# A change to a kernel

A Trainium2 kernel in Tile. Each change is traced through the code before it is run; then its result is given, and at the end why.

## The inputs

From the reference program:

~~~python
D_MODEL = 1024
BATCH = 1
SEQ = 1024
DEPTH = 2
N_MIXERS = 2
CONV_EXPAND = 2
CONV_WIDTH = D_MODEL * CONV_EXPAND
CONV_K = 3
HEAD_DIM = 64
HEADS_PER_GROUP = D_MODEL // HEAD_DIM
DILATED_GROUPS = ((128, 1), (512, 4), (2048, 16))
N_GROUPS = len(DILATED_GROUPS)
ATTN_WIDTH = HEADS_PER_GROUP * HEAD_DIM
QKV_COLS = N_GROUPS * 3 * ATTN_WIDTH
BLOCK = 128
N_BUCKETS = 32
MAX_DISTANCE = 2048
EPS = 1e-6
N_CONV_LAYERS = (DEPTH + 1) // 2
N_ATTN_LAYERS = DEPTH // 2
kernel_name = "hybrid_shortconv_dilated_attn_trunk"
_drawn_inputs = setup_inputs
def setup_inputs(seed: int = 0) -> dict:
    key = jax.random.key(seed)
    ks = jax.random.split(key, 12)
    f32 = jnp.float32
    nc, na = N_CONV_LAYERS, N_ATTN_LAYERS
    x = jax.random.normal(ks[0], (BATCH, SEQ, D_MODEL), f32)
    conv_norm = 1.0 + 0.1 * jax.random.normal(ks[1], (nc, D_MODEL), f32)
    conv_w_in = jax.random.normal(ks[2], (nc, D_MODEL, 4 * CONV_WIDTH), f32) * D_MODEL ** -0.5
    conv_w = jax.random.normal(ks[3], (nc, CONV_K, CONV_WIDTH), f32) * CONV_K ** -0.5
    conv_w_out = jax.random.normal(ks[4], (nc, CONV_WIDTH, D_MODEL), f32) * CONV_WIDTH ** -0.5
    attn_norm = 1.0 + 0.1 * jax.random.normal(ks[5], (na, D_MODEL), f32)
    attn_w_in = jax.random.normal(ks[6], (na, D_MODEL, QKV_COLS + ATTN_WIDTH), f32) * D_MODEL ** -0.5
    attn_q_gain = 1.0 + 0.1 * jax.random.normal(ks[7], (na, N_GROUPS, HEAD_DIM), f32)
    attn_k_gain = 1.0 + 0.1 * jax.random.normal(ks[8], (na, N_GROUPS, HEAD_DIM), f32)
    attn_w_out = jax.random.normal(ks[9], (na, ATTN_WIDTH, D_MODEL), f32) * ATTN_WIDTH ** -0.5
    rel_bias = 0.5 * jax.random.normal(ks[10], (N_BUCKETS, N_GROUPS * HEADS_PER_GROUP), f32)
    return {"x": x, "conv_norm": conv_norm, "conv_w_in": conv_w_in, "conv_w": conv_w,
            "conv_w_out": conv_w_out, "attn_norm": attn_norm, "attn_w_in": attn_w_in,
            "attn_q_gain": attn_q_gain, "attn_k_gain": attn_k_gain, "attn_w_out": attn_w_out,
            "rel_bias": rel_bias}
def setup_inputs(seed=0):
    import zlib
    import numpy as np
    out = dict(_drawn_inputs(seed))
    spreads = {}
    factors = {'attn_norm': 4.017, 'attn_q_gain': 8.0, 'attn_k_gain': 8.0}
    for name, (base, spread) in spreads.items():
        noise = np.random.default_rng([zlib.crc32(name.encode()), seed]).standard_normal(out[name].shape)
        drawn = base * np.exp(spread * noise) if base else spread * noise
        out[name] = __import__('jax').numpy.asarray(drawn.astype(out[name].dtype))
    for name, factor in factors.items():
        out[name] = (out[name] * factor).astype(out[name].dtype)
    return out
~~~

## The kernel

This version passes the check below. Parts that the changes do not touch are left out, as marked.

~~~python
import math
from contextlib import ExitStack
import numpy as np
import concourse.bass as bass
import concourse.tile as tile
from concourse import mybir
from concourse._compat import with_exitstack
F32 = mybir.dt.float32
F32R = mybir.dt.float32r
I32 = mybir.dt.int32
AF = mybir.ActivationFunctionType
OP = mybir.AluOpType
AX = mybir.AxisListType
PSUM = bass.MemoryType.PSUM
DRAM = bass.MemoryType.DRAM
P = 128
D = 1024
S = 1024
KT = D // P
HALF = 512
E = 2048
NE = E // P
H = 16
HP = H // 2
G = 3
EPS = 1e-6
NEG = -1.0e30
@with_exitstack
def trunk(ctx: ExitStack, tc: tile.TileContext, a, out):
    nc = tc.nc
    consts = ctx.enter_context(tc.tile_pool(name="consts", bufs=1))
    dram = ctx.enter_context(tc.tile_pool(name="dram", bufs=1, space=DRAM))
    pp = ctx.enter_context(tc.tile_pool(name="pp", bufs=3, space=PSUM))
    even = ctx.enter_context(tc.tile_pool(name="even", bufs=1, side="right"))
    nc.gpsimd.memset(even.tile([P, 8], F32, name="even"), 0.0)
    def const(name, shape):
        t = consts.tile(shape, F32, name=name)
        nc.gpsimd.dma_start(t, a[name])
        return t
    def load_w(src, n=1024, parts=1):
        w = {}
        list(load_parts(w, 0, src, parts, n))
        return w[0]
    def load_parts(w, k, src, parts, n=1024):
        lo = wp.tile([P, 1024], F32R, name="wlo", tag="wlo", bufs=3)[:, :n]
        hi = wp.tile([P, 1024], F32R, name="whi", tag="whi", bufs=3)[:, :n]
        raw = wp.tile([P, 1024], F32, name="wraw", tag="wraw", bufs=2)[:, :n]
        w[k] = hi, lo
        for c in range(parts):
            cs = slice(c * n // parts, (c + 1) * n // parts)
            nc.sync.dma_start(raw[:, cs], src[:, cs])
            nc.scalar.activation(hi[:, cs], raw[:, cs], AF.Copy)
            nc.vector.tensor_tensor(lo[:, cs], raw[:, cs], hi[:, cs].bitcast(F32), op=OP.subtract)
            yield
    def rsqrt(pool, src, n, name, y=None):
        if y is None:
            y = pool.tile([P, n], F32, name=name, tag=name)
        t = pool.tile([P, n], F32, name=name + "t", tag=name + "t")
        nc.vector.tensor_scalar(y.bitcast(I32), src.bitcast(I32), -0.5, 1597463007.0, op0=OP.mult, op1=OP.add)
        for _ in range(3):
            nc.vector.tensor_tensor(t, y, y, op=OP.mult)
            nc.vector.scalar_tensor_tensor(t, t, -0.5, src, op0=OP.mult, op1=OP.mult)
            nc.vector.scalar_tensor_tensor(y, t, 1.5, y, op0=OP.add, op1=OP.mult)
        return y
    g1 = consts.tile([P, KT], F32, name="conv_norm")
    nc.sync.dma_start(g1, a["conv_norm"])
    ident = const("ident", [P, P])
    ones = consts.tile([P, 1], F32, name="ones")
    nc.gpsimd.memset(ones, 1.0)
    ms2 = consts.tile([P, 8], F32, name="ms2")
    rtok = consts.tile([P, 8], F32, name="rtok")
    er2 = consts.tile([P, 32], F32, name="er2")
    sqacc = consts.tile([P, S], F32, name="sqacc")
    def mean_square(pool, acc, ps, n, view):
        for j in range(n):
            nc.tensor.matmul(ps[:, j:j + 1], view(acc, j), ones, start=True, stop=True)
    def stats(hf, pool, tmp):
        h4 = slice(4 * hf, 4 * hf + 4)
        ps = pool.tile([P, HALF], F32, name="pp", tag="pp")
        mean_square(tmp, sqacc, ps, 4, lambda t, j: t[:, hf * HALF + j * P:hf * HALF + (j + 1) * P])
        nc.vector.tensor_scalar(ms2[:, h4], ps[:, :4], 1.0 / D, EPS, op0=OP.mult, op1=OP.add)
        rsqrt(tmp, ms2[:, h4], 4, "rt", rtok[:, h4])
    def spread(hf, pool, tmp):
        cs = slice(hf * HALF, hf * HALF + HALF)
        for src in (rtok, ms2):
            pb = pool.tile([P, HALF], F32, name="pp", tag="pp")
# ... lines 87 to 89 left out
            if src is rtok:
                nc.scalar.activation(R1[:, cs], pb, AF.Copy)
            else:
                mt = tmp.tile([P, HALF], F32, name="tmp", tag="tmp", bufs=3 if hf else 1)
# ... lines 94 to 97 left out
    x1d = dram.tile([KT, P, S], F32, name="x1d")
    vecd = dram.tile([G, H, 512], F32, name="vecd")
    sk0 = dram.tile([H, P * 385], F32, name="sk0")
    sk1 = dram.tile([H, P * 385], F32, name="sk1")
    sk2 = dram.tile([H, P * 257], F32, name="sk2")
    yd = dram.tile([HP, P, S], F32, name="yd")
    nld = dram.tile([HP, S, 2, 4], F32, name="nld")
    fd = dram.tile([HP, G, 2, S], F32, name="fd")
    ydc = dram.tile([2, NE, P, HALF], F32, name="ydc")
    with tc.tile_pool(name="wq", bufs=1) as wq, tc.tile_pool(name="sl", bufs=1) as sl, \
            tc.tile_pool(name="rp", bufs=1, side="right") as rp, tc.tile_pool(name="cps", bufs=4, space=PSUM) as cps, \
            tc.tile_pool(name="cst", bufs=1, space=PSUM) as cst:
        R = rp.tile([P, S], F32, name="R")
        R2 = sqacc
        B = {}
        def block(tag):
            return sl.tile([P, 4, 2, HALF], F32R, name=tag, tag=tag)
        def ftile():
            t = cp.tile([P, HALF], F32, name="f", tag="f", bufs=15)
            return t
        def raw_w(src, parts=1):
            t = wq.tile([P, 1024], F32, name="wr", tag="wr", bufs=2)
            for c in range(parts):
                cs = slice(c * 1024 // parts, (c + 1) * 1024 // parts)
                nc.sync.dma_start(t[:, cs], src[:, cs])
            return t
        def split_w(src):
            t = wq.tile([P, 2, HALF], F32R, name="ws", tag="ws", bufs=8)
            nc.scalar.activation(t[:, 0], src, AF.Copy)
            nc.vector.tensor_tensor(t[:, 1], src, t[:, 0].bitcast(F32), op=OP.subtract)
            return t
        def load_x(hf):
            cs = slice(hf * HALF, hf * HALF + HALF)
            for kt in range(KT):
                xt = ftile()
                if kt % 4 == 0:
                    B[kt // 4, hf] = block(("b11", "b21", "b12", "b22")[2 * hf + kt // 4])
                if hf == kt == 0:
                    r0 = raw_w(a["conv_w_in"][0, 0], 2)
                    W[0] = [split_w(r0[:, :HALF])]
                nc.sync.dma_start(xt, a["x"][hf, kt])
                hi, lo = (B[kt // 4, hf][:, kt % 4, i] for i in range(2))
                nc.scalar.activation(hi, xt, AF.Copy, scale=g1[:, kt:kt + 1])
                nc.vector.scalar_tensor_tensor(lo, xt, g1[:, kt:kt + 1], hi.bitcast(F32), op0=OP.mult,
                                               op1=OP.subtract)
                if hf == kt == 0:
                    W[0].append(split_w(r0[:, HALF:]))
                if kt == 0:
                    nc.scalar.activation(sqacc[:, cs], xt, AF.Square)
                else:
                    nc.scalar.activation(xt, xt, AF.Square)
                    nc.gpsimd.tensor_tensor(sqacc[:, cs], sqacc[:, cs], xt, op=OP.add)
        def mixed(T):
            for i in range(4):
                v = {}
                for c in ((0, 0), (0, 1), (1, 1), (1, 0)):
                    v[c] = ftile()
                    nc.gpsimd.tensor_tensor(v[c], B[c][:, i, 0].bitcast(F32), B[c][:, i, 1].bitcast(F32), op=OP.add)
                a11, a12, a22, a21 = (v[c] for c in ((0, 0), (0, 1), (1, 1), (1, 0)))
                nc.vector.tensor_tensor(a11, a12, a11, op=OP.subtract)
                nc.vector.tensor_tensor(a12, a22, a12, op=OP.subtract)
                nc.vector.tensor_tensor(a22, a22, a11, op=OP.subtract)
                nc.vector.tensor_tensor(a21, a21, a22, op=OP.subtract)
                for n, t in ((2, a22), (1, a11), (3, a12), (4, a21)):
                    if i == 0:
                        T[n] = block(("t1", "t2", "t3", "b12")[n - 1])
                    nc.scalar.activation(T[n][:, i, 0], t, AF.Copy)
                    nc.vector.tensor_tensor(T[n][:, i, 1], t, T[n][:, i, 0].bitcast(F32), op=OP.subtract)
                yield
        rts = {}
        def row_stats(hf):
            cs = slice(hf * HALF, hf * HALF + HALF)
            ps = cst.tile([P, HALF], F32, name="st", tag="st")
            mean_square(cp, sqacc, ps, 4, lambda t, j: t[:, hf * HALF + j * P:hf * HALF + (j + 1) * P])
            ms = cp.tile([P, 4], F32, name="ms", tag="ms")
            nc.vector.tensor_scalar(ms, ps[:, :4], 1.0 / D, EPS, op0=OP.mult, op1=OP.add)
            rts[hf] = rsqrt(cp, ms, 4, "rt")
        def row_spread(hf):
            cs = slice(hf * HALF, hf * HALF + HALF)
            rt = rts[hf]
            pb = cst.tile([P, HALF], F32, name="st", tag="st")
            for j in range(4):
                nc.tensor.transpose(pb[:, j * P:(j + 1) * P], rt[:, j:j + 1].to_broadcast([P, P]), ident)
            nc.scalar.activation(R[:, cs], pb, AF.Copy)
            nc.scalar.activation(R2[:, cs], R[:, cs], AF.Square)
        cw = const("conv_w", [P, NE, 3])
        g2 = const("attn_norm", [P, KT])
        def tables(v):
            if v == 0:
                nc.gpsimd.dma_start(rel[:32], a["rel_bias"])
                nc.gpsimd.memset(rel[32:33], NEG)
            oh = ftile()[:33]
            nc.gpsimd.dma_start(oh, a["onehot"][v])
            def use():
                pv = cst.tile([P, HALF], F32, name="st", tag="st")
                nc.tensor.matmul(pv[:H], rel[:, v * H:(v + 1) * H], oh, start=True, stop=True)
                vs = ftile()[:H]
                nc.scalar.activation(vs, pv[:H], AF.Copy)
                nc.gpsimd.dma_start(vecd[v], vs)
            return use
        def skew(v, h0):
            sk, w = ((sk0, 384), (sk1, 384), (sk2, 256))[v]
            nc.gpsimd.dma_start(sk[h0:h0 + 4].rearrange("h (i m) -> i h m", m=w + 1)[:, :, :w],
                                vecd[v, h0:h0 + 4][None, :, :w].to_broadcast([P, 4, w]))
        with tc.tile_pool(name="cp", bufs=2, side="right") as cp, \
                tc.manual_schedule(engines={mybir.EngineType.PE}):
            rel = cp.tile([33, G * H], F32, name="rel", tag="rel", bufs=1)
            VB, US, TS, SZ = {}, {}, {}, {}
            def half(hf):
                return slice(hf * HALF, hf * HALF + HALF)
            def vb_of(e):
                if e not in VB:
                    VB[e] = cp.tile([P, 2 + S], F32, name="vb", tag="vb")
                    nc.gpsimd.memset(VB[e][:, 0:2], 0.0)
                return VB[e]
            def gate_z(e, hf, z):
                nc.scalar.activation(z, z, AF.Silu)
                nc.gpsimd.tensor_tensor(z, z, R[:, half(hf)], op=OP.mult)
                SZ[e, hf] = z
            def taps(e, hf):
                t = ftile()
                o, vb = hf * HALF, VB[e]
                nc.scalar.activation(t, vb[:, o:o + HALF], AF.Copy, scale=cw[:, e, 0:1])
                nc.vector.scalar_tensor_tensor(t, vb[:, o + 1:o + 1 + HALF], cw[:, e, 1:2], t, op0=OP.mult, op1=OP.add)
                nc.vector.scalar_tensor_tensor(t, vb[:, o + 2:o + 2 + HALF], cw[:, e, 2:3], t, op0=OP.mult, op1=OP.add)
                TS[e, hf] = t
            def close(e, hf, b):
                t = TS[e, hf]
                nc.vector.tensor_tensor(t, b, t, op=OP.mult)
                nc.gpsimd.tensor_tensor(t, t, SZ[e, hf], op=OP.mult)
                nc.gpsimd.dma_start(ydc[hf, e], t)
            W = {}
            def products(k, hf, pool=cps):
                ps = pool.tile([P, HALF], F32, name="pp", tag="pp")
                for kt in range(KT):
                    w, b = W[k][kt // 4], B[kt // 4, hf]
                    ws = slice(kt % 4 * P, kt % 4 * P + P)
                    nc.tensor.matmul(ps, w[:, 0, ws], b[:, kt % 4, 0], start=(kt == 0), stop=False)
                    nc.tensor.matmul(ps, w[:, 0, ws], b[:, kt % 4, 1], start=False, stop=False)
                    nc.tensor.matmul(ps, w[:, 1, ws], b[:, kt % 4, 0], start=False, stop=(kt == KT - 1))
                return ps
            def evac(e, k, hf, ps):
                cs = half(hf)
                if k == 0:
                    US[e, hf] = ftile()
                    nc.vector.tensor_tensor(US[e, hf], ps, R2[:, cs], op=OP.mult)
                elif k == 1:
                    nc.vector.tensor_tensor(vb_of(e)[:, 2 + hf * HALF:2 + hf * HALF + HALF], ps, US[e, hf], op=OP.mult)
                elif k == 2:
                    z = ftile()
                    nc.vector.tensor_tensor(z, ps, R[:, cs], op=OP.mult)
                    gate_z(e, hf, z)
                else:
                    taps(e, hf)
                    close(e, hf, ps)
            def plain_w(e, k, parts):
                r = raw_w(a["conv_w_in"][e, k], parts)
                W[k] = [split_w(r[:, :HALF]), split_w(r[:, HALF:])]
            with tc.manual_schedule(engines={mybir.EngineType.Activation}):
                ps = {}
                load_x(0)
                plain_w(0, 1, 2)
                plain_w(0, 2, 2)
                ps[0, 0] = products(0, 0)
                load_x(1)
                ps[1, 0] = products(1, 0)
                ps[2, 0] = products(2, 0)
                ps[0, 1] = products(0, 1)
                row_stats(0)
                ps[1, 1] = products(1, 1, pp)
                row_spread(0)
                ps[2, 1] = products(2, 1, pp)
                for k in range(3):
                    evac(0, k, 0, ps[k, 0])
                plain_w(0, 3, 2)
                row_stats(1)
                ps[3, 0] = products(3, 0)
                row_spread(1)
                for k in range(3):
                    evac(0, k, 1, ps[k, 1])
                evac(0, 3, 0, ps[3, 0])
                evac(0, 3, 1, products(3, 1))
            T = {}
            mix = mixed(T)
            for k in range(4):
                plain_w(1, k, 2)
                for hf in range(2):
                    evac(1, k, hf, products(k, hf))
                next(mix)
            def prepare(e, pr):
                w = {}
                r1, r2 = raw_w(a["conv_w_in"][e, 2 * pr], 2), raw_w(a["conv_w_in"][e, 2 * pr + 1], 2)
                lo_, up_ = slice(0, HALF), slice(HALF, 1024)
                def mix(x, y, op):
                    t = wq.tile([P, HALF], F32, name="sr", tag="sr", bufs=3)
                    nc.gpsimd.tensor_tensor(t, x, y, op=op)
                    return t
                w[1] = split_w(r1[:, lo_])
                yield w
                w[2] = split_w(r1[:, up_])
                yield w
                s1 = mix(r2[:, lo_], r2[:, up_], OP.add)
                s2 = mix(s1, r1[:, lo_], OP.subtract)
                w[6] = split_w(s2)
                yield w
                w[5] = split_w(s1)
                yield w
                s3 = mix(r1[:, lo_], r2[:, lo_], OP.subtract)
                w[7] = split_w(s3)
                yield w
                w[4] = split_w(r2[:, up_])
                yield w
                s4 = mix(r1[:, up_], s2, OP.subtract)
                w[3] = split_w(s4)
                yield w
            def product(ps, w, b, new, end):
                for k in range(4):
                    ws = slice(k * P, k * P + P)
                    nc.tensor.matmul(ps, w[:, 0, ws], b[:, k, 0], start=new and k == 0, stop=False,
                                     skip_group_check=not new)
                    nc.tensor.matmul(ps, w[:, 0, ws], b[:, k, 1], start=False, stop=False, skip_group_check=not new)
                    nc.tensor.matmul(ps, w[:, 1, ws], b[:, k, 0], start=False, stop=end and k == 3,
                                     skip_group_check=not new)
            def copied(ps):
                t = ftile()
                nc.scalar.activation(t, ps, AF.Copy)
                return t
            def added(ps, m):
                nc.vector.tensor_tensor(m, ps, m, op=OP.add)
                return m
            def pair(e, pr, w):
                v = {}
                X = lambda: v["x"]
                def p1():
                    v["x"] = pp.tile([P, HALF], F32, name="pp", tag="pp")
                    product(v["x"], w[1], B[0, 0], True, True)
                    v["m1"] = copied(v["x"])
                def p2():
                    z = cps.tile([P, HALF], F32, name="pp", tag="pp")
                    product(z, w[2], B[1, 0], True, True)
                    c11 = added(z, v["m1"])
                    if pr == 0:
                        nc.gpsimd.tensor_tensor(c11, c11, R2[:, half(0)], op=OP.mult)
                        US[e, 0] = c11
                    else:
                        nc.gpsimd.tensor_tensor(c11, c11, R[:, half(0)], op=OP.mult)
                        gate_z(e, 0, c11)
                def p6():
                    product(v["x"], w[6], T[2], False, True)
                    v["u2"] = copied(v["x"])
                def p5():
                    v["z"] = cps.tile([P, HALF], F32, name="pp", tag="pp")
                    product(v["z"], w[5], T[1], True, True)
                def p7():
                    product(v["x"], w[7], T[3], False, True)
                    v["c22"] = added(v["z"], copied(v["x"]))
                def p4():
                    product(v["x"], w[4], T[4], False, True)
                    if pr == 0:
                        nc.vector.tensor_tensor(vb_of(e)[:, 2:2 + HALF], v["x"], US[e, 0], op=OP.mult)
                        taps(e, 0)
                    else:
                        close(e, 0, v["x"])
                def p3():
                    product(v["z"], w[3], B[1, 1], False, True)
                    c12 = added(v["z"], v["u2"])
                    if pr == 0:
                        nc.gpsimd.tensor_tensor(c12, c12, R2[:, half(1)], op=OP.mult)
                        nc.vector.tensor_tensor(vb_of(e)[:, 2 + HALF:2 + S], v["c22"], c12, op=OP.mult)
                        taps(e, 1)
                    else:
                        nc.gpsimd.tensor_tensor(c12, c12, R[:, half(1)], op=OP.mult)
                        gate_z(e, 1, c12)
                        close(e, 1, v["c22"])
                return {1: p1, 2: p2, 3: p3, 4: p4, 5: p5, 6: p6, 7: p7}
            pairs = [(e, pr) for e in range(2, NE) for pr in range(2)]
            gens = [iter(prepare(*pairs[0]))]
            w = [list(gens[0])[-1]]
            last = None
            for n in range(len(pairs)):
                e, pr = pairs[n]
                if pr == 0:
                    if 3 <= e < 6:
                        use()
                    if 2 <= e < 5:
                        use = tables(e - 2)
                    if e >= 4:
                        skew((e - 4) // 4, 4 * ((e - 4) % 4))
                now = pair(e, pr, w[n])
                nxt = prepare(*pairs[n + 1]) if n + 1 < len(pairs) else iter(())
                for name, who in ((1, now), (2, now), (4, last), (6, now), (5, now), (3, last), (7, now)):
                    if who is not None:
                        who[name]()
                    got = next(nxt, None)
                    if got is not None and len(w) == n + 1:
                        w.append(got)
                last = now
            last[4]()
            last[3]()
    wp = ctx.enter_context(tc.tile_pool(name="wp", bufs=4, reuse_waits="tile"))
    bigp = ctx.enter_context(tc.tile_pool(name="bigp", bufs=1, side="right", reuse_waits="tile"))
    with tc.tile_pool(name="op", bufs=3, reuse_waits="tile") as op, \
            tc.tile_pool(name="x1p", bufs=10, reuse_waits="tile") as x1p, \
            tc.tile_pool(name="yq", bufs=1, reuse_waits="tile") as yq:
        x1t = {}
        h1 = None
        Y = {}
        def halves(hf, kt):
            return Y[hf, kt // 4][:, kt % 4, 0], Y[hf, kt // 4][:, kt % 4, 1]
        def split(hf):
            for kt in range(NE):
                if kt % 4 == 0:
                    Y[hf, kt // 4] = yq.tile([P, 4, 2, HALF], F32R, name="yq", tag=f"yq{kt // 4}")
                hi, lo = halves(hf, kt)
                y = op.tile([P, HALF], F32, name="yr", tag="yr", bufs=4)
                nc.sync.dma_start(y, ydc[hf, kt])
                nc.scalar.activation(hi, y, AF.Copy)
                nc.vector.tensor_tensor(lo, y, hi.bitcast(F32), op=OP.subtract)
        def make_h1(hf, dt):
            cs = slice(hf * HALF, hf * HALF + HALF)
            hi, lo = h1[:, dt, 0, cs], h1[:, dt, 1, cs]
            nc.scalar.activation(hi, x1t[hf, dt], AF.Copy, scale=g2[:, dt:dt + 1])
            nc.vector.scalar_tensor_tensor(lo, x1t[hf, dt], g2[:, dt:dt + 1], hi.bitcast(F32), op0=OP.mult,
                                           op1=OP.subtract)
        for hf in range(2):
            cs = slice(hf * HALF, hf * HALF + HALF)
            split(hf)
            if hf == 1:
                h1 = bigp.tile([P, KT, 2, S], F32R, name="h1", tag="big")
                for dt in range(KT):
                    make_h1(0, dt)
            for dt in range(KT):
                xt = op.tile([P, HALF], F32, name="xr", tag="xr")
                nc.gpsimd.dma_start(xt, a["x"][hf, dt])
                ps = pp.tile([P, HALF], F32, name="pp", tag="pp")
                for c in range(2):
                    whi, wlo = load_w(a["conv_w_out"][dt, c])
                    for k8 in range(8):
                        kt = c * 8 + k8
                        ws = slice(k8 * P, k8 * P + P)
                        hi, lo = halves(hf, kt)
                        nc.tensor.matmul(ps, whi[:, ws], hi, start=(kt == 0), stop=False)
                        nc.tensor.matmul(ps, whi[:, ws], lo, start=False, stop=False)
                        nc.tensor.matmul(ps, wlo[:, ws], hi, start=False, stop=(kt == NE - 1))
                x1 = x1p.tile([P, HALF], F32, name="x1", tag="x1")
                x1t[hf, dt] = x1
                nc.vector.tensor_tensor(x1, ps, xt, op=OP.add)
                nc.gpsimd.dma_start(x1d[dt, :, cs], x1)
                if dt == 0:
                    nc.scalar.activation(sqacc[:, cs], x1, AF.Square)
                else:
                    sq = op.tile([P, HALF], F32, name="sq", tag="sq", bufs=2)
                    nc.scalar.activation(sq, x1, AF.Square)
                    nc.gpsimd.tensor_tensor(sqacc[:, cs], sqacc[:, cs], sq, op=OP.add)
                if hf == 1:
                    make_h1(1, dt)
# ... lines 454 to 459 left out
    with tc.tile_pool(name="opp", bufs=1, space=PSUM) as opp, tc.tile_pool(name="ptp", bufs=2, space=PSUM) as ptp, \
            tc.tile_pool(name="sp", bufs=2, space=PSUM) as sp, \
            tc.tile_pool(name="ap", bufs=2) as ap, tc.tile_pool(name="sm", bufs=2) as sm, \
            tc.manual_schedule(engines={mybir.EngineType.PE}):
        def temp(shape):
            t = ap.tile(shape, F32, name="tmp", tag="tmp", bufs=3)
            return t
        def raw_tile():
            t = ap.tile([P, HALF], F32, name="raw", tag="raw", bufs=4)
            return t
        def qk_tile(dt):
            t = ap.tile([P, S], dt, name="qk", tag="qk", bufs=9)
            return t
        def blk(t, g, b):
            if g == 0:
                return t[:, b * P:(b + 1) * P]
            if g == 1:
                return t.rearrange("p (n s c) -> p c n s", n=2, c=4)[:, b // 2, b % 2]
            return t.rearrange("p (i r) -> p r i", r=8)[:, b]
# ... lines 479 to 481 left out
        def item(load=None):
            it = {"load": load, "thunks": [], "w": None}
            items.append(it)
            return it
        def project(it, load, hfs, done):
            it = item(load) if it is None else it
            def kt_step(hf, kt):
                cs = slice(hf * HALF, hf * HALF + HALF)
                whi, wlo = it["w"]
                if kt == 0:
                    it["ps"] = pp.tile([P, HALF], F32, name="pp", tag="pp")
                ps = it["ps"]
                ws = slice(kt * P, kt * P + P)
                nc.tensor.matmul(ps, whi[:, ws], h1[:, kt, 0, cs], start=(kt == 0), stop=False)
                nc.tensor.matmul(ps, whi[:, ws], h1[:, kt, 1, cs], start=False, stop=False)
                nc.tensor.matmul(ps, wlo[:, ws], h1[:, kt, 0, cs], start=False, stop=(kt == KT - 1))
                if kt == KT - 1:
                    done(hf, ps)
# ... lines 500 to 502 left out
        SZ = {}
        def proj_z(hp):
            def done(hf, ps):
                cs = slice(hf * HALF, hf * HALF + HALF)
                zs = temp([P, HALF])
                nc.vector.tensor_tensor(zs, ps, R1[:, cs], op=OP.mult)
                if hf == 0:
                    SZ[hp] = ap.tile([P, S], F32, name="sz", tag="sz", bufs=1)
                nc.scalar.activation(SZ[hp][:, cs], zs, AF.Silu)
            project(None, lambda: load_w(a["wz"][hp]), (0, 1), done)
        QK = {}
        def proj_qk(hp, g):
            u = {}
            def done(which):
                def f(hf, ps):
                    if "st" not in u:
                        u["st"] = sm.tile([P, 2, 32], F32, name="st", tag="st")
                    raw = raw_tile()
                    u[which, hf] = raw
                    nc.scalar.activation(raw, ps, AF.Copy, scale=gain[:, g, which:which + 1])
                    sq = temp([P, HALF])
                    nc.scalar.activation(sq, ps, AF.Square)
                    nc.vector.tensor_reduce(out=u["st"][:, which, hf * 16:(hf + 1) * 16],
                                            in_=sq.rearrange("p (c q) -> p c q", q=32), op=OP.add, axis=AX.X,
                                            apply_transpose=True)
                return f
            for which in range(2):
                project(None, lambda which=which: load_w(a["wqk"][hp, g, which]), (0, 1), done(which))
            def norm():
                pst = pp.tile([P, HALF], F32, name="pp", tag="pp")
                nc.tensor.matmul(pst[:, :64], swap, u["st"].rearrange("p w c -> p (w c)"), start=True, stop=True)
                ag = sm.tile([P, 2, 32], F32, name="ag", tag="ag")
                nc.vector.scalar_tensor_tensor(ag, pst[:, :64].rearrange("p (w c) -> p w c", w=2), 8.0 / 64,
                                               er2[:, None, :].to_broadcast([P, 2, 32]), op0=OP.mult, op1=OP.add)
                u["ri"] = rsqrt(sm, ag.rearrange("p w c -> p (w c)"), 64, "ri")
                QK[hp, g] = [qk_tile(F32) for _ in range(2)]
            def scale(which, hf):
# ... lines 540 to 547 left out
                o = t[which].rearrange("p (c s) -> p s c", c=c)[:, hf * n:(hf + 1) * n]
                eng = nc.vector if which == 0 else nc.gpsimd
                eng.tensor_tensor(o, raw.rearrange("p (s c) -> p s c", c=c), rb.rearrange("p (s c) -> p s c", c=c),
                                  op=OP.mult)
            return [norm] + [lambda w=w, hf=hf: scale(w, hf) for hf in range(2) for w in range(2)]
        VS = {}
        def proj_v(hp, g):
            vt = []
            def done(hf, ps):
                if hf == 0:
                    vt.append(ap.tile([P, S], F32, name="vt", tag="vt", bufs=1))
                cs = slice(hf * HALF, hf * HALF + HALF)
                nc.vector.tensor_tensor(vt[0][:, cs], ps, R1[:, cs], op=OP.mult)
            project(None, lambda: load_w(a["wv"][hp, g]), (0, 1), done)
            def turn(q):
                if q == 0:
                    VS[hp, g] = ap.tile([P, 8, P], F32, name="V", tag="V", bufs=2)
                pv = pp.tile([P, 4, P], F32, name="pp", tag="pp")
                for i in range(4):
                    nc.tensor.transpose(pv[:, i], blk(vt[0], g, 4 * q + i), ident)
                copy(VS[hp, g][:, 4 * q:4 * q + 4], pv)
            return [lambda q=q: turn(q) for q in range(2)]
        O = {}
        flip = [0]
        def copy(dst, src):
            flip[0] += 1
            if flip[0] % 2:
                nc.vector.tensor_copy(dst, src)
            else:
                nc.scalar.activation(dst, src, AF.Copy)
        def attention(hp, g):
            u = {}
            lo, up = slice(0, 64), slice(64, 128)
            def prefetch():
                bt = []
                n = 128 if g == 2 else 256
                sk, w = ((sk0, 384), (sk1, 384), (sk2, 256))[g]
                for s in range(2):
                    b0 = ap.tile([P, 256], F32, name="bt", tag="bt", bufs=4)
                    nc.gpsimd.dma_start(b0[:, :n], sk[2 * hp + s, 127:127 + P * w]
                                        .rearrange("(i m) -> i m", m=w)[:, :n])
                    bt.append(b0)
                u["bt"] = bt
            def begin():
                u["nl"] = sm.tile([P, 8, 4], F32, name="nl", tag="nl", bufs=3)
            def nml(j, s):
                return u["nl"][:, j, s:s + 1], u["nl"][:, j, 2 + s:3 + s]
            def make(js, first):
                c, xs, pts = [], [], []
                def A():
                    if first:
                        begin()
                    q, k = QK[hp, g]
                    ps = [sp.tile([P, 4, P], F32, name="ps", tag="ps") for _ in range(2)]
                    todo = []
                    for n, j in enumerate(js):
                        alone = g == 2 or (j == 0 if g == 0 else j % 2 == 0)
                        x0, nk = (n if g == 2 else 2 * n), 1 if alone else 2
                        vb = [j] if alone else [j - 1, j]
                        kv = slice(vb[0] * P, (j + 1) * P)
                        for s, hs in enumerate((lo, up)):
                            out_ = ps[s][:, x0:x0 + nk].rearrange("p a b -> p (a b)")
                            nc.tensor.matmul(out_, q[hs, j * P:(j + 1) * P], k[hs, kv], start=True, stop=True)
                        todo.append((x0, nk, j, slice(0 if nk == 2 or g == 2 else 128, 256 if nk == 2 or g < 2 else 128)))
                        c.extend((x0 + i, j, vb[i], i == 0, i == nk - 1) for i in range(nk))
                    for s in range(2):
                        xs.append(ap.tile([P, 4, P], F32, name="xs", tag="xs", bufs=4))
                        for x0, nk, j, bs in todo:
                            nm, L = nml(j, s)
                            x = xs[s][:, x0:x0 + nk].rearrange("p a b -> p (a b)")
                            nc.vector.tensor_tensor_reduce(out=x, in0=ps[s][:, x0:x0 + nk].rearrange("p a b -> p (a b)"),
                                                           in1=u["bt"][s][:, bs], op0=OP.add, op1=OP.min, scale=-1.0,
                                                           scalar=3e38, accum_out=nm)
                            nc.scalar.activation(x, x, AF.Exp, bias=nm, scale=-1.0, accum_out=L)
                def B():
                    if g == 2 and js[0] == 0:
                        u["ml"] = sm.tile([P, 8, 2, 4], F32, name="ml", tag="ml", bufs=1)
                        nc.gpsimd.dma_start(u["ml"], nld[hp].rearrange("(i r) g e -> i r g e", r=8))
                    n = len(c)
                    for s in range(2):
                        pt = ptp.tile([P, 4, P], F32, name="pt", tag="pt")
                        for i in range(n):
                            nc.tensor.transpose(pt[:, i], xs[s][:, c[i][0]], ident)
                        pts.append(ap.tile([P, 4, P], F32, name="pts", tag="pts"))
                        copy(pts[s][:, :n], pt[:, :n])
                def C():
                    if js[0] % 4 == 0:
                        u["po"] = opp.tile([P, 4, P], F32, name="po", tag="po")
                    po = u["po"]
                    V = VS[hp, g]
                    for i, (x, j, vb, f, l) in enumerate(c):
                        for s, hs in enumerate((lo, up)):
                            nc.tensor.matmul(po[hs, j % 4], V[:, vb, hs], pts[s][:, i], start=f, stop=l)
                    if js[-1] % 4 == 3:
                        finish(js[-1] // 4)
                return [A, B, C]
            def finish(q):
                if q == 0:
                    O[hp, g] = ap.tile([P, S], F32, name="o", tag="o", bufs=3)
# ... lines 647 to 658 left out
                elif g == 1:
                    for n in range(2):
                        nc.gpsimd.dma_start(nld[hp, :, 1].rearrange("(n s c) e -> n s c e", n=2, c=4)[n],
                                            u["nl"].rearrange("p (c n) e -> p n c e", n=2)[:, n])
                else:
                    weights()
            def weights():
                ml = u["ml"]
                nm, L = u["nl"][:, :, 0:2], u["nl"][:, :, 2:4]
                f = sm.tile([P, 8, 3, 2], F32, name="f", tag="f", bufs=1)
                den = sm.tile([P, 8, 3, 2], F32, name="den", tag="den", bufs=1)
                mx = sm.tile([P, 8, 1, 2], F32, name="mx", tag="mx", bufs=1)
                fo = sm.tile([P, 3, 2, 8], F32, name="fo", tag="fo", bufs=1)
                nc.vector.tensor_tensor(mx[:, :, 0], ml[:, :, 0, 0:2], ml[:, :, 1, 0:2], op=OP.min)
                nc.vector.tensor_tensor(mx[:, :, 0], mx[:, :, 0], nm, op=OP.min)
                nc.vector.tensor_tensor(f[:, :, 0:2], mx.to_broadcast([P, 8, 2, 2]), ml[:, :, :, 0:2], op=OP.subtract)
                nc.vector.tensor_tensor(f[:, :, 2], mx[:, :, 0], nm, op=OP.subtract)
                nc.scalar.activation(f, f, AF.Exp)
                nc.vector.tensor_tensor(den[:, :, 0:2], f[:, :, 0:2], ml[:, :, :, 2:4], op=OP.mult)
                nc.vector.tensor_tensor(den[:, :, 2], f[:, :, 2], L, op=OP.mult)
                nc.vector.tensor_tensor(den[:, :, 0], den[:, :, 0], den[:, :, 1], op=OP.add)
                nc.vector.tensor_tensor(mx[:, :, 0], den[:, :, 0], den[:, :, 2], op=OP.add)
                nc.vector.reciprocal(mx, mx)
                nc.vector.tensor_tensor(fo.rearrange("p w s r -> p r w s"), f, mx.to_broadcast([P, 8, 3, 2]), op=OP.mult)
                nc.gpsimd.dma_start(fd[hp].rearrange("w s (i r) -> i w s r", r=8), fo)
                for w in range(G):
                    fb = ap.tile([P, S], F32, name="fb", tag="fb", bufs=2)
# ... lines 686 to 688 left out
            def D():
                o = [O[hp, w] for w in range(G)]
                for hf in range(2):
                    cs = slice(hf * HALF, hf * HALF + HALF)
                    for w in range(G):
                        eng = nc.gpsimd if w == 0 else nc.vector
                        eng.tensor_tensor(o[w][:, cs], o[w][:, cs], u["fb", w][:, cs], op=OP.mult)
                    nc.vector.tensor_tensor(o[1][:, cs], o[1][:, cs], o[2][:, cs], op=OP.add)
                    nc.vector.tensor_tensor(o[1][:, cs], o[1][:, cs], o[0][:, cs], op=OP.add)
                    nc.vector.tensor_tensor(SZ[hp][:, cs], o[1][:, cs], SZ[hp][:, cs], op=OP.mult)
                if hp < 6:
                    nc.gpsimd.dma_start(yd[hp], SZ[hp])
                else:
                    split_y(hp, SZ[hp])
            steps = []
            for q in range(2):
                for js in ([[4 * q, 4 * q + 1, 4 * q + 2, 4 * q + 3]] if g == 2 else
                           [[4 * q, 4 * q + 1], [4 * q + 2, 4 * q + 3]]):
                    steps.append(make(js, not steps))
# ... lines 708 to 715 left out
        for n, (hp, g) in enumerate(units):
# ... lines 717 to 721 left out
            for i, f in enumerate(norm):
                th.insert((5, 7, 10, 13, 16)[i] + i, (0.15 if i == 0 else 0.0, f))
            if n == 0:
                items[1]["thunks"].insert(4, (1.0, lambda: stats(1, pp, sm)))
                items[2]["thunks"].insert(4, (1.0, lambda: spread(1, pp, ap)))
            marks[hp, g] = turns[-1][0]
        def load_y(kt):
            t = qk_tile(F32)
            nc.sync.dma_start(t, yd[kt])
            return t
        def split_y(kt, src, hfs=(0, 1)):
# ... lines 733 to 736 left out
            else:
                if "t" not in y2:
                    y2["t"] = bigp.tile([P, KT, 2, S], F32R, name="y2", tag="big")
                y2[kt] = [y2["t"][:, kt, 0], y2["t"][:, kt, 1]]
            hi, lo = y2[kt]
            for hf in hfs:
                cs = slice(hf * HALF, hf * HALF + HALF)
                nc.scalar.activation(hi[:, cs], src[:, cs], AF.Copy)
                nc.vector.tensor_tensor(lo[:, cs], src[:, cs], hi[:, cs].bitcast(F32), op=OP.subtract)
        def early():
            y2["raw"] = [load_y(0), load_y(1)]
            split_y(0, y2["raw"][0])
            split_y(1, y2["raw"][1])
            y2["raw"] += [load_y(2), load_y(3)]
        def late(hf):
            if hf == 0:
                y2["raw"] += [load_y(4), load_y(5)]
            for kt in range(2, 6):
                split_y(kt, y2["raw"][kt], (hf,))
        part = {}
        def out1(dt):
            it = item(lambda: load_w(a["wo1"][dt], 768))
            def step(hf, kt):
                cs = slice(hf * HALF, hf * HALF + HALF)
                if hf == 0 and kt == 0:
                    if dt < 6:
                        part[dt] = qk_tile(F32)
                    else:
                        part[dt] = ap.tile([P, S], F32, name="V", tag="V", bufs=2)
                    nc.gpsimd.dma_start(part[dt], x1d[dt])
                whi, wlo = it["w"]
                if kt == 0:
                    it["ps", hf] = pp.tile([P, HALF], F32, name="pp", tag="pp")
# ... lines 770 to 785 left out
        for at, (t0, t1) in turns[:-1]:
            items[at]["thunks"].insert(4, (0.5, t0))
            items[at]["thunks"].insert(10, (0.5, t1))
        t0, t1 = ((0.5, fn) for fn in turns[-1][1])
        first = items[tail]["thunks"]
        first[:] = ([(0.0, lambda: late(0))] + first[0:2] + first[6:8] + [t0] + first[2:4] + [t1] +
                    first[4:6] + [(0.0, lambda: late(1)), wait] + first[8:])
        flat = []
        ends = {}
# ... lines 795 to 804 left out
        def fill(to):
            while pos[0] < len(flat) and pos[1] < to:
                c, f = flat[pos[0]]
                f()
                pos[0] += 1
                pos[1] += c
        LEAD = 14.0
        LAST = 15.0
        steps = []
        begins = {}
        AHEAD = 1
# ... lines 816 to 834 left out
        for dt in range(KT):
            ws = slice(dt * P, dt * P + P)
            for hf in range(2):
                cs = slice(hf * HALF, hf * HALF + HALF)
                ps = pp.tile([P, HALF], F32, name="pp", tag="pp")
# ... lines 840 to 846 left out
def t5_bucket(dist):
    d = np.maximum(dist, 1).astype(np.float32)
    large = 16 + (np.log(d / np.float32(16)) / np.float32(math.log(2048 / 16)) * np.float32(16)).astype(np.int32)
    return np.where(dist < 16, dist, np.minimum(large, 31))
def onehots():
    oh = np.zeros((G, 33, 512), np.float32)
    m = np.arange(512)
    n = 127 - m
    for v, (step, dil, ok) in enumerate([
            (255 - m, 1, m < 383),
            (255 - m, 4, m < 383),
            (n // 2, 16, (m < 255) & (n % 2 == 0))]):
        ok = ok & (step >= 0) & (step <= 128)
        row = np.where(ok, t5_bucket(np.clip(step, 0, 128) * dil), 32)
        oh[v, row, m] = 1.0
    return oh
def blocks(w, kt, n):
    k, c = w.shape
    return np.ascontiguousarray(w.reshape(k // (kt * P), kt, P, c // n, n).transpose(3, 0, 2, 1, 4)
                                .reshape(c // n, k // (kt * P), P, kt * n))
def kernel(x, conv_norm, conv_w_in, conv_w, conv_w_out, attn_norm, attn_w_in, attn_q_gain, attn_k_gain, attn_w_out,
# ... lines 868 to 879 left out
    arrays = {
# ... lines 881 to 891 left out
        "gain": f(np.tile(np.stack([np.asarray(attn_q_gain)[0], np.asarray(attn_k_gain)[0]], 1), (1, 1, 2))
# ... lines 893 to 899 left out
    args = {n: nc.dram_tensor(f"in_{n}", v.shape, mybir.dt.from_np(v.dtype), kind="ExternalInput").ap()
            for n, v in arrays.items()}
    o = nc.dram_tensor("out_x", (KT, P, S), F32, kind="ExternalOutput").ap()
# ... lines 903 to 907 left out
~~~

## The check

Each version is built for the chip and then run in the instruction-level simulator with its race detector on. The run must end, and the outputs must be finite and agree with the reference within bounds. A version can fail by a data race, a semaphore race, a deadlock, NaN or inf, wrong values, a read of memory that it has not written, or a refusal by the build. The simulator fills memory that was never written with NaN and refuses most reads of bytes that still belong to an earlier tile. Tile gives a tile its slot at its first write; tiles of one tag take their slots in the order in which the code first writes them, while other ready work may be reordered; a deadlock over slots is found when the kernel is built. The race detector takes semaphore waits and drains, with what follows from them, as order. Queue order serves between TensorE's matmuls and transposes, except in the row-tile case below; on another engine it does not order a compute instruction's write after an earlier compute instruction's read, whatever the distance. It also counts as data races, when nothing orders them, two engines on one PSUM bank and 32-partition quadrant, reads included; two matmuls from different row tiles of one tiling mode into one bank and quadrant; and two Pool instructions in which different Q7 cores both read or both write the same 16 partitions, the cores being counted from each operand's start partition. A wait on an engine's compute instruction covers its earlier compute instructions. Most reads of SBUF or PSUM bytes last written under another tensor's name are refused, padding included.

## Change 1, to the kernel above

~~~diff
--- before.py
+++ after.py
@@ -109,7 +109,7 @@
             tc.tile_pool(name="cst", bufs=1, space=PSUM) as cst:
         R = rp.tile([P, S], F32, name="R")
         R2 = sqacc
-        B = {}
+        B, X = {}, {}
         def block(tag):
             return sl.tile([P, 4, 2, HALF], F32R, name=tag, tag=tag)
         def ftile():
@@ -129,7 +129,7 @@
         def load_x(hf):
             cs = slice(hf * HALF, hf * HALF + HALF)
             for kt in range(KT):
-                xt = ftile()
+                xt = X[hf, kt] = ftile()
                 if kt % 4 == 0:
                     B[kt // 4, hf] = block(("b11", "b21", "b12", "b22")[2 * hf + kt // 4])
                 if hf == kt == 0:
@@ -142,28 +142,38 @@
                                                op1=OP.subtract)
                 if hf == kt == 0:
                     W[0].append(split_w(r0[:, HALF:]))
+        def squares(hf, k0, k1):
+            cs = slice(hf * HALF, hf * HALF + HALF)
+            for kt in range(k0, k1):
+                xt = X[hf, kt]
                 if kt == 0:
                     nc.scalar.activation(sqacc[:, cs], xt, AF.Square)
                 else:
                     nc.scalar.activation(xt, xt, AF.Square)
                     nc.gpsimd.tensor_tensor(sqacc[:, cs], sqacc[:, cs], xt, op=OP.add)
         def mixed(T):
+            def whole(parts):
+                t = ftile()
+                nc.gpsimd.tensor_tensor(t, parts[:, 0].bitcast(F32), parts[:, 1].bitcast(F32), op=OP.add)
+                return t
+            def put(n, i, t):
+                if i == 0:
+                    T[n] = block(("t1", "t2", "t3", "b12")[n - 1])
+                nc.scalar.activation(T[n][:, i, 0], t, AF.Copy)
+                nc.vector.tensor_tensor(T[n][:, i, 1], t, T[n][:, i, 0].bitcast(F32), op=OP.subtract)
             for i in range(4):
-                v = {}
-                for c in ((0, 0), (0, 1), (1, 1), (1, 0)):
-                    v[c] = ftile()
-                    nc.gpsimd.tensor_tensor(v[c], B[c][:, i, 0].bitcast(F32), B[c][:, i, 1].bitcast(F32), op=OP.add)
-                a11, a12, a22, a21 = (v[c] for c in ((0, 0), (0, 1), (1, 1), (1, 0)))
+                a11, a12, a22 = (whole(B[c][:, i]) for c in ((0, 0), (0, 1), (1, 1)))
                 nc.vector.tensor_tensor(a11, a12, a11, op=OP.subtract)
                 nc.vector.tensor_tensor(a12, a22, a12, op=OP.subtract)
                 nc.vector.tensor_tensor(a22, a22, a11, op=OP.subtract)
+                for n, t in ((2, a22), (1, a11), (3, a12)):
+                    put(n, i, t)
+                yield
+            for i in range(4):
+                a21, a22 = whole(B[1, 0][:, i]), whole(T[2][:, i])
                 nc.vector.tensor_tensor(a21, a21, a22, op=OP.subtract)
-                for n, t in ((2, a22), (1, a11), (3, a12), (4, a21)):
-                    if i == 0:
-                        T[n] = block(("t1", "t2", "t3", "b12")[n - 1])
-                    nc.scalar.activation(T[n][:, i, 0], t, AF.Copy)
-                    nc.vector.tensor_tensor(T[n][:, i, 1], t, T[n][:, i, 0].bitcast(F32), op=OP.subtract)
-                yield
+                put(4, i, a21)
+            yield
         rts = {}
         def row_stats(hf):
             cs = slice(hf * HALF, hf * HALF + HALF)
@@ -254,16 +264,20 @@
                 r = raw_w(a["conv_w_in"][e, k], parts)
                 W[k] = [split_w(r[:, :HALF]), split_w(r[:, HALF:])]
             with tc.manual_schedule(engines={mybir.EngineType.Activation}):
-                ps = {}
+                ps, T = {}, {}
+                mix = mixed(T)
                 load_x(0)
                 plain_w(0, 1, 2)
+                squares(0, 0, 4)
                 plain_w(0, 2, 2)
                 ps[0, 0] = products(0, 0)
+                squares(0, 4, 8)
                 load_x(1)
                 ps[1, 0] = products(1, 0)
                 ps[2, 0] = products(2, 0)
                 ps[0, 1] = products(0, 1)
                 row_stats(0)
+                squares(1, 0, 8)
                 ps[1, 1] = products(1, 1, pp)
                 row_spread(0)
                 ps[2, 1] = products(2, 1, pp)
@@ -271,19 +285,19 @@
                     evac(0, k, 0, ps[k, 0])
                 plain_w(0, 3, 2)
                 row_stats(1)
+                next(mix)
                 ps[3, 0] = products(3, 0)
                 row_spread(1)
                 for k in range(3):
                     evac(0, k, 1, ps[k, 1])
                 evac(0, 3, 0, ps[3, 0])
                 evac(0, 3, 1, products(3, 1))
-            T = {}
-            mix = mixed(T)
             for k in range(4):
                 plain_w(1, k, 2)
+                if k < 3:
+                    next(mix)
                 for hf in range(2):
                     evac(1, k, hf, products(k, hf))
-                next(mix)
             def prepare(e, pr):
                 w = {}
                 r1, r2 = raw_w(a["conv_w_in"][e, 2 * pr], 2), raw_w(a["conv_w_in"][e, 2 * pr + 1], 2)
@@ -373,6 +387,7 @@
             pairs = [(e, pr) for e in range(2, NE) for pr in range(2)]
             gens = [iter(prepare(*pairs[0]))]
             w = [list(gens[0])[-1]]
+            next(mix)
             last = None
             for n in range(len(pairs)):
                 e, pr = pairs[n]
@@ -396,11 +411,13 @@
             last[3]()
     wp = ctx.enter_context(tc.tile_pool(name="wp", bufs=4, reuse_waits="tile"))
     bigp = ctx.enter_context(tc.tile_pool(name="bigp", bufs=1, side="right", reuse_waits="tile"))
+    nc.gpsimd.memset(bigp.tile([P, 80], F32, name="even2", tag="even2"), 0.0)
     with tc.tile_pool(name="op", bufs=3, reuse_waits="tile") as op, \
             tc.tile_pool(name="x1p", bufs=10, reuse_waits="tile") as x1p, \
             tc.tile_pool(name="yq", bufs=1, reuse_waits="tile") as yq:
         x1t = {}
         h1 = None
+        nc.gpsimd.memset(op.tile([P, 104], F32, name="even", tag="even", bufs=1), 0.0)
         Y = {}
         def halves(hf, kt):
             return Y[hf, kt // 4][:, kt % 4, 0], Y[hf, kt // 4][:, kt % 4, 1]
@@ -421,6 +438,7 @@
                                            op1=OP.subtract)
         for hf in range(2):
             cs = slice(hf * HALF, hf * HALF + HALF)
+            first = [load_w(a["conv_w_out"][0, c]) for c in range(2)]
             split(hf)
             if hf == 1:
                 h1 = bigp.tile([P, KT, 2, S], F32R, name="h1", tag="big")
@@ -431,7 +449,7 @@
                 nc.gpsimd.dma_start(xt, a["x"][hf, dt])
                 ps = pp.tile([P, HALF], F32, name="pp", tag="pp")
                 for c in range(2):
-                    whi, wlo = load_w(a["conv_w_out"][dt, c])
+                    whi, wlo = load_w(a["conv_w_out"][dt, c]) if dt else first[c]
                     for k8 in range(8):
                         kt = c * 8 + k8
                         ws = slice(k8 * P, k8 * P + P)
~~~

### Trace

1. Hunks in order.
- `B, X = {}, {}` and `xt = X[hf, kt] = ftile()`: sixteen x tiles (tag "f", 15 slots) are kept by name.
- `squares(hf, k0, k1)`: the squares leave `load_x`. They touch `X`, `sqacc`, Activation and Pool.
- `mixed`: the first loop makes T[2], T[1], T[3]. A second loop rebuilds a22 from T[2] and makes T[4] (tag "b12").
- Schedule: squares are spread through the manual Activation block, `next(mix)` runs once there, three times for k<3, and once after `gens`.
- `even2` (320 bytes in bigp) and `even` (416 bytes in op) are memsets never read.
- `first`: the two dt=0 weight loads move before `split(hf)` (tags wlo, whi, wraw).

2. Are names and generator trips right? `mixed` yields four times in the first loop and once after the second. Calls: one after `row_stats(1)` (i=0), k=0,1,2 (i=1,2,3), then the fifth (second loop). No call exceeds the five yields. `X = lambda: v["x"]` is local to `pair`, and `def mix` is local to `prepare`, so `next(mix)` in the outer body still names the generator. T is one dictionary, filled before `p6`, `p5`, `p7` and `p4` read it.

3. Do the "f" slots suffice?
- `load_x(0)` writes 8 tiles. Activation's order is then the w1 split, squares kt 0..3, the w2 split, squares kt 4..7, and the copies of `load_x(1)`.
- The second half's first 7 tiles take free slots. The 8th needs one release from half 0, which rests on squares placed earlier on Activation and on Pool adds that depend only on them. No square of half 0 needs an x tile of half 1.
- The next new "f" tiles are US[0,0] and z of `evac(0, k, 0)`, then three of mix i=0. At worst 8 + 2 + 3 = 13 are live, and the 8 are released by `squares(1, 0, 8)`, which precedes those evacuations on Activation. US[0,0] dies at the vb multiply.
- `evac` of half 1 adds US and z. By then the X tiles' last users are already ahead in order. No cycle of slots appears.

4. Is `sqacc` complete before it is read, given that R2 is the same tile?
- `row_stats(0)` reads columns 0..511 after `squares(0,0,4)` and `squares(0,4,8)` are traced. kt=0 writes the columns and kt=1..7 add.
- `squares(1,0,8)` touches columns 512..1023 and stands before `row_stats(1)`.
- `row_spread(0)` overwrites only columns 0..511 after that half's matmuls have been traced. `row_spread(1)` follows `row_stats(1)`. Traced dependencies order each pair.

5. Can the in-place square spoil an x tile someone needs? `hi` and `lo` both read xt in `load_x`, traced before `activation(xt, xt, AF.Square)`. The Vector read is an earlier accessor, so Tile makes the Activation write wait. Half 1's `lo` reads are likewise traced before `squares(1, 0, 8)`.

6. Does the manual Activation order lock against manual PE?
- Around the new call Activation has: Silu of z(0,0), w3 splits, T copies for i=0, then the R copies of `row_spread(1)`.
- The T copies need Pool sums of B and Vector differences. B is complete in all four blocks since `load_x(1)`. Neither needs `products(3, 0)`.
- PE has `products(3,0)` before the transposes of `row_spread(1)`. It needs W[3], copied earlier, and a cps bank freed by `evac(0,0,0)`, which needs R2 from `row_spread(0)`, earlier on both queues.
- The single cst bank alternates stats, spread, stats, spread as traced, and the added squares use no PSUM. The chain always points backwards.

7. Is T[4] written over live B[0,1]? The "b12" tag serves hf=1, kt//4=0, hence B[0,1]. Its last readers are mix i=3 (a12) and `products(3, 1)` for e=1. Both are traced before the fifth `next(mix)`, so the release depends only on work already in order. T1, T2 and T3 have fresh tags: writing them during e=0 displaces nothing.

8. Is the algebra kept? Before: a11←A12−A11, a12←A22−A12, a22←A22−a11, a21←A21−a22. Now the first three are identical, and a22 is rebuilt as T[2] high plus low. The pair is a split of that same value, just as B is a split of its data, so only a tiny rounding change results. T[2] is not overwritten later: "t2" is allocated once. B[1,0] holds A21 and is never replaced. Shapes: `B[c][:, i]` is [P,2,512] and `parts[:, 0]` is [P,512]. The operands are SBUF, legal for Pool.

9. Who first uses T[4]? `last[4]` at n=1 runs `product(v["x"], w[4], T[4], False, True)`. The fifth `next(mix)` is traced before n=0, with all four i written. Its eight "f" tiles are short-lived.

10. Does the early weight load starve wlo/whi? Two pairs of three are held across `split(hf)`. dt=0 consumes them as c=0 and c=1, and dt=1, c=0 takes the third. For hf=1 the first loads need releases from hf=0's last matmuls, traced before. wraw's two slots are freed by each pair's own copy and subtract. `split(1)` waits on the yq blocks through hf=0 matmuls, which need no hf=1 weights. PE is not under a manual schedule here. The index `[0, c]` matches dt=0, and `load_w` returns (hi, lo), as unpacked.

11. Does space hold? Second phase, bytes per partition: bigp 65536, wp 32768, op 18432, x1p 20480, yq 65536, together 202752. Printed consts come to 5060 and the even pool to 32, giving 207844. The additions bring 208580. The Trainium skill gives about 208 KiB usable, so about 4,200 remain. Lines 454 to 459 are left out, and so is where R1, swap and gain are placed, so this total is not complete. A 2048-byte `tmp` plus swap would still fit. R1 as a separate 4096-byte tile beside them would not.

12. Can the attention phase settle R1? bigp 65536, wp 32768, printed ap tags 104448, printed sm tags about 3328, consts 5060 and even 32 make 211172. A separate 4096-byte R1 would already exceed about 208 KiB in the passing version, so R1 must share existing storage such as `sqacc`. With swap 512 and gain 24 the sum is 211708, and `even2` makes 212028, which fits. That corrects the doubt in step 11: the second phase also fits. The memsets themselves are legal Pool writes with no reader.

13. Weighing. No printed line yields a race, a cycle, a stale read or a wrong operand. The riskiest new access is the rebuild of a22 from T[2] followed by T[4] taking B[0,1]'s slot, closed by the fifth `next(mix)` standing after the last `products` of e=1 and before `pairs` is walked. The remaining doubt is unprinted space use. The forecast is that it passes.

Verdict before the run: it passes the check (chance of passing: 87 in 100).

### Result

The version passed the check.

## Why change 1 passed

A near version deadlocked:

~~~text
DeadlockException: Deadlock detected!
Tile vb_1084 (needed by I-1085, InstMemset from kernel.py::215) is waiting for a slot of tag 'vb' (without tag= or offset=, a tile's tag is its name) of pool 'cp' (bufs=2); all of that tag's slots are held by vb_418, vb_693.
Tile b12_474 (needed by I-475, InstActivation from kernel.py::168) is waiting for a slot of tag 'b12' (without tag= or offset=, a tile's tag is its name) of pool 'sl' (bufs=1); all of that tag's slots are held by b12_217.
[cut]
~~~

From that version to this one:

~~~diff
--- before.py
+++ after.py
@@ -153,20 +153,26 @@
                     nc.gpsimd.tensor_tensor(sqacc[:, cs], sqacc[:, cs], xt, op=OP.add)
         def mixed(T):
+            def whole(parts):
+                t = ftile()
+                nc.gpsimd.tensor_tensor(t, parts[:, 0].bitcast(F32), parts[:, 1].bitcast(F32), op=OP.add)
+                return t
+            def put(n, i, t):
+                if i == 0:
+                    T[n] = block(("t1", "t2", "t3", "b12")[n - 1])
+                nc.scalar.activation(T[n][:, i, 0], t, AF.Copy)
+                nc.vector.tensor_tensor(T[n][:, i, 1], t, T[n][:, i, 0].bitcast(F32), op=OP.subtract)
             for i in range(4):
-                v = {}
-                for c in ((0, 0), (0, 1), (1, 1), (1, 0)):
-                    v[c] = ftile()
-                    nc.gpsimd.tensor_tensor(v[c], B[c][:, i, 0].bitcast(F32), B[c][:, i, 1].bitcast(F32), op=OP.add)
-                a11, a12, a22, a21 = (v[c] for c in ((0, 0), (0, 1), (1, 1), (1, 0)))
+                a11, a12, a22 = (whole(B[c][:, i]) for c in ((0, 0), (0, 1), (1, 1)))
                 nc.vector.tensor_tensor(a11, a12, a11, op=OP.subtract)
                 nc.vector.tensor_tensor(a12, a22, a12, op=OP.subtract)
                 nc.vector.tensor_tensor(a22, a22, a11, op=OP.subtract)
+                for n, t in ((2, a22), (1, a11), (3, a12)):
+                    put(n, i, t)
+                yield
+            for i in range(4):
+                a21, a22 = whole(B[1, 0][:, i]), whole(T[2][:, i])
                 nc.vector.tensor_tensor(a21, a21, a22, op=OP.subtract)
-                for n, t in ((2, a22), (1, a11), (3, a12), (4, a21)):
-                    if i == 0:
-                        T[n] = block(("t1", "t2", "t3", "b12")[n - 1])
-                    nc.scalar.activation(T[n][:, i, 0], t, AF.Copy)
-                    nc.vector.tensor_tensor(T[n][:, i, 1], t, T[n][:, i, 0].bitcast(F32), op=OP.subtract)
-                yield
+                put(4, i, a21)
+            yield
         rts = {}
         def row_stats(hf):
@@ -382,4 +388,5 @@
             gens = [iter(prepare(*pairs[0]))]
             w = [list(gens[0])[-1]]
+            next(mix)
             last = None
             for n in range(len(pairs)):
~~~

The easiest place to break was T[4], because `block("b12")` reuses the only slot of B[0,1]. That block is still read by `a12` at i=1..3 and by every hf=1 `products` of e=1. The first `next(mix)` now stands inside `tc.manual_schedule` for Activation, which keeps that engine in written order.

The near version wrote T[4] in that first trip. Its message shows b12_474, needed by InstActivation I-475, waiting for b12_217, likely B[0,1]. Behind that copy, in order, stand the R copies of `row_spread(1)` and the Activation part of `taps`. So the readers that would release b12_217 could not finish. The vb line is likely the consequence: e=2's vb waits on those of e=0 and e=1.

This version makes only T[2], T[1], T[3] in the first loop, whose tags are fresh. `put(4, i, a21)` runs in a second loop, reached by the fifth `next(mix)` after all of e=1. The rebuild `whole(T[2][:, i])` supplies a22.

The older kernel also wrote T[4] at i=0, but after the manual Activation block, where other ready Activation work could go ahead. The rule is slot release after all accessors, from the message and the code's order.

On a chip. No chip run of this version is shown, and a pass in the simulator leaves that open.

The trace in hindsight. Step 7 decided it, with step 9 placing the first use of T[4]: B[0,1]'s last readers all precede the fifth `next(mix)`. The counts hold: five yields and five calls, 8 + 2 + 3 = 13 "f" tiles, 202752 bytes of second-phase pools and 104448 bytes of ap tags. Step 12 rested on left-out lines when it placed R1 in shared storage and sized swap and gain. The pass settles that the build found space and no slot cycle, but not where R1 lives. Step 7 did not spell out that an early T[4] write would block Activation's fixed order; the near version's message shows it.

To carry over. When a step that writes a new tile into a single-slot tag is moved into a manually ordered engine block, check that every remaining reader of the old tile can finish without anything later on that engine.
